# A change to a kernel

A Trainium2 kernel in raw Bass. Each change is traced through the code before it is run; then its result is given, and at the end why.

## The inputs

From the reference program:

~~~python
D_MODEL = 1024
BATCH = 1
SEQ = 256
DEPTH = 1
POOL_WINDOWS = (2, 4, 8, 16)
POOL_WIDTH = D_MODEL // 2
POOL_GROUP = POOL_WIDTH // len(POOL_WINDOWS)
HEAD_DIM = 64
N_HEADS = (D_MODEL // 2) // HEAD_DIM
N_KV_HEADS = 2
ATTN_WIDTH = N_HEADS * HEAD_DIM
KV_WIDTH = N_KV_HEADS * HEAD_DIM
WINDOW = 128
BLOCK = 128
ROPE_THETA = 500000.0
ROT_DIM = HEAD_DIM // 4
MIX_WIDTH = POOL_WIDTH + ATTN_WIDTH
IN_WIDTH = POOL_WIDTH + ATTN_WIDTH + 2 * KV_WIDTH
D_FF = 2816
EPS = 1e-6
NEG_INF = -1e30
CHUNK = 64
Q_BLOCK = 128
N_MEM = 256
SSD_HEADS = 16
SSD_HEAD_DIM = 64
SSD_D_INNER = SSD_HEADS * SSD_HEAD_DIM
SSD_GROUPS = 4
SSD_STATE = 128
SSD_CONV = 4
SSD_XBC = SSD_D_INNER + 2 * SSD_GROUPS * SSD_STATE
MLA_HEADS = 16
MLA_Q_RANK = 384
MLA_KV_RANK = 256
MLA_NOPE = 64
MLA_ROPE = 32
MLA_V = 64
ROPE_THETA_2 = 10000.0
MIX_WIDTH_2 = SSD_D_INNER + MLA_HEADS * MLA_V
IN_SSD = SSD_D_INNER + SSD_XBC + SSD_HEADS
IN_MLA = MLA_Q_RANK + MLA_KV_RANK + MLA_ROPE
MEM_HEADS = 4
def setup_inputs(seed=0):
    out = dict(first_inputs(seed))
    for name, value in second_inputs(seed + 1).items():
        if name != "x":
            out[name + "_2"] = value
    return out
def setup_inputs(seed=0):
    import zlib
    import numpy as np
    out = dict(_drawn_inputs(seed))
    spreads = {}
    factors = {'sinks': 5.391,
     'ffn2_post': 3.181,
     'norm_mix_w_2': 4.384,
     'ssd_conv_b_2': 8.0,
     'ssd_norm_w_2': 6.729,
     'mla_q_norm_w_2': 8.0,
     'mla_kv_norm_w_2': 8.0,
     'norm_memx_w_2': 8.0,
     'norm_mem_w_2': 8.0,
     'norm_ffn_w_2': 6.183,
     'ffn_conv_b_2': 26.319,
     'norm_final_w_2': 22.069,
     'ssd_d_2': 24.293}
    for name, (base, spread) in spreads.items():
        noise = np.random.default_rng([zlib.crc32(name.encode()), seed]).standard_normal(out[name].shape)
        drawn = base * np.exp(spread * noise) if base else spread * noise
        out[name] = __import__('jax').numpy.asarray(drawn.astype(out[name].dtype))
    for name, factor in factors.items():
        out[name] = (out[name] * factor).astype(out[name].dtype)
    return out
~~~

## The kernel

This version passes the check below. Parts that the changes do not touch are left out, as marked.

~~~python
from contextlib import ExitStack
import numpy as np
import concourse.bass as bass
from concourse import mybir
F32 = mybir.dt.float32
F32R = mybir.dt.float32r
BF16 = mybir.dt.bfloat16
I32 = mybir.dt.int32
ACT = mybir.ActivationFunctionType
ALU = mybir.AluOpType
AX = mybir.AxisListType
P = 128
TT = 2
S = TT * P
D = 1024
KT = D // P
DFF = 2816
EPS = 1e-6
# ... lines 19 to 23 left out
SH, SP_, SG, SN = 16, 64, 4, 128
# ... lines 25 to 33 left out
FC = 256
NCH = DFF // FC
RING = 3
UW = 2048
LAYERS = [("f0", 3 * NCH), ("win", 5), ("wout", 4), ("f1", 3 * NCH), ("in2", 15), ("qup", 3),
          ("kvup", 2), ("out_ssd", 4), ("out_mla", 4), ("mk", 4), ("mv", 4), ("mq", 4), ("mo", 4),
          ("f2", 3 * NCH)]
U0, _n = {}, 0
for _name, _k in LAYERS:
# ... lines 43 to 48 stand in the diff
NIDX = {n: i for i, (n, _) in enumerate(NORMS)}
BY_TILE = ("f0", "win", "f1", "in2", "f2")
TILE_ENDS = ("f0", "wout", "f1", "mo", "f2")
SCALE_FIRST = ("wout", "out_ssd", "mk", "mq")
GROUPS = [("swa", g, (1, 2), 4, HD) for g in range(2)] + [("mla", g, (1, 2), 4, MV) for g in range(4)] \
    + [("mem", g, (2, 2), 2, MEMD) for g in range(2)]
ROWS, _at = {}, {0: 0, 1: 0, 2: 0, 3: 0}
for _name, _tile, _k in [("mix_pre", 0, 8), ("ffn2_pre", 0, 8), ("norm_mix_w_2", 0, 8),
# ... lines 57 to 75 left out
C_ID, C_TRI, C_GT, C_BAND, C_MASK, C_FREQ = 0, 128, 256, 384, 384 + 4 * 384, 384 + 4 * 384 + 256
NFREQ = ROT1 // 2 + ROT2 // 2
C_N = C_FREQ + NFREQ
def constants():
# ... lines 80 to 85 left out
    for g, w in enumerate(POOL_WINDOWS):
        m = ((t[:, None] <= t[None, :]) & (t[:, None] > t[None, :] - w)) / np.minimum(t + 1, w)[None, :]
        m = m - np.eye(S)
        at = C_BAND + g * 384
# ... lines 90 to 93 left out
    f1 = THETA1 ** (-np.arange(0, ROT1, 2) / ROT1)
# ... lines 95 to 102 left out
def two_blocks(nc, a, consts, mla_rows, out):
    with ExitStack() as ctx:
        def sb(name, shape, dt=F32):
            return ctx.enter_context(nc.sbuf_tensor(name, shape, dt))
        def sem(name):
            return ctx.enter_context(nc.semaphore(name))
        raw = [sb(f"raw{i}", [P, UW]) for i in range(RING)]
        w_hi = [sb(f"w_hi{i}", [P, UW], F32R) for i in range(RING)]
        w_lo = [sb(f"w_lo{i}", [P, UW], F32R) for i in range(RING)]
        X = sb("X", [P, TT, D])
        xs = sb("xs", [P, TT, D])
        xT_hi = sb("xT_hi", [P, KT, S], F32R)
        xT_lo = sb("xT_lo", [P, KT, S], F32R)
        hT_hi = sb("hT_hi", [P, 2, S], F32R)
        hT_lo = sb("hT_lo", [P, 2, S], F32R)
# ... lines 118 to 129 left out
        post_ssq = sb("post_ssq", [P, TT])
        half_ssq = sb("half_ssq", [P, TT, 2])
        post_rstd = sb("post_rstd", [P, TT])
# ... lines 133 to 144 left out
        sink_exp = sb("sink_exp", [P, 2, TT, 4])
        p_sum = sb("p_sum", [P, 2, TT, 4])
        den = sb("den", [P, 2, TT, 4])
        rec = sb("rec", [P, 2, TT, 4])
# ... lines 149 to 154 stand in the diff
            if len(dims) == 2:
                return v.rearrange("p (a b) -> p a b", a=dims[0])
            if len(dims) == 3:
# ... lines 158 to 195 left out
        PROB = {"swa": (9728, 12800, 1536), "mla": (4448, 9568, 1536), "mem": (12288, 14336, 1024)}
        def prob(gi):
            at, _, n = PROB[GROUPS[gi][0]]
            return view(at + gi % 2 * n, n)
        def prob_T(gi):
            _, at, n = PROB[GROUPS[gi][0]]
            return view(at + gi % 2 * n, n)
        ps = ctx.enter_context(nc.psum_tensor("ps", [P, 8, 512], F32))
        dn = ps[:, 4:8, :].rearrange("p (t h) n -> p t (h n)", t=TT)
# ... lines 205 to 216 left out
        weights_in = [sem(f"weights_in{i}") for i in range(RING)]
        (rounded, resid, unit_used) = map(sem, ("rounded", "resid", "unit_used"))
        x_in = [sem(f"x_in{t}") for t in range(TT)]
        (small_in, pos_in, ident_in, rows_in, gain_in, mem_in, mask_rows_in, out_written) = map(sem, (
            "small_in", "pos_in", "ident_in", "rows_in", "gain_in", "mem_in", "mask_rows_in", "out_written"))
        (cols_ps, cols_ready, consts_bf, half_ready) = map(sem, ("cols_ps", "cols_ready", "consts_bf", "half_ready"))
        (ang_ready, trig_ready) = map(sem, ("ang_ready", "trig_ready"))
        (ssq_done, rstd_done, scaled, xt_ps, xt_hi, xt_lo) = map(sem, (
# ... lines 225 to 237 stand in the diff
            "rope1_done", "k_pad_done", "qT1_ps", "kT1_ps", "qT1_ready", "kT1_ready"))
        (sc_ps, negm_ready, p_ready, pT_ps, pT_ready, o_ps, o_ready) = map(sem, (
            "sc_ps", "negm_ready", "p_ready", "pT_ps", "pT_ready", "o_ps", "o_ready"))
        (in2_act, in2_dve, xbT_ps, conv_first, conv_tap, xbc_ready) = map(sem, (
            "in2_act", "in2_dve", "xbT_ps", "conv_first", "conv_tap", "xbc_ready"))
        (dt_arg, dt_exp, adt_ready, dt_ready, cum_ps, cum_exp, cb_ps, cbm_ready) = map(sem, (
            "dt_arg", "dt_exp", "adt_ready", "dt_ready", "cum_ps", "cum_exp", "cb_ps", "cbm_ready"))
        off_read, side_added = sem("off_read"), sem("side_added")
        (xs_ps, xs_tok_ready, xdt_ready, skip_ready, xd_end_ready, steps_ready, dm_ps, dm_exp, dm_masked, y_ps,
         off_ps, y_ready) = map(sem, ("xs_ps", "xs_tok_ready", "xdt_ready", "skip_ready", "xd_end_ready",
                                      "steps_ready", "dm_ps", "dm_exp", "dm_masked", "y_ps", "off_ps", "y_ready"))
        (q2_act, q2_dve, kv_ps, kv_act, kv_dve, k_rope_done, k_rope_spread, rope2_done, mT_ps, mT_act,
         mT_dve) = map(sem, ("q2_act", "q2_dve", "kv_ps", "kv_act", "kv_dve", "k_rope_done",
                             "k_rope_spread", "rope2_done", "mT_ps", "mT_act", "mT_dve"))
        (m_act, m_dve, m3_ps, m3_act, m3_dve) = map(sem, ("m_act", "m_dve", "m3_ps", "m3_act", "m3_dve"))
        (act_step, dve_step, pool_step) = map(sem, ("act_step", "dve_step", "pool_step"))
        def kt_of(name):
            parts = dict(NORMS)[name]
            return -(-sum(parts) // P) if parts else KT
        def kts(name, k=0):
            i = NIDX[name]
            return sum(kt_of(n) * (TT if n in BY_TILE else 1) for n, _ in NORMS[:i]) + k
        def turn_at(name, t, k):
            b = (4 + 2 * t, 5 + 2 * t, 2, 3)[k // 2]
            return ps[:, b, k % 2 * P:k % 2 * P + P]
        REAL = [n for n, p in NORMS if p]
        def parts_done(name):
            return sum(TT * len(dict(NORMS)[n]) for n in REAL[:REAL.index(name) + 1])
        END = {name: U0[name] + n for name, n in LAYERS}
        TURN_BANK = {n: 4 if n in ("f0", "win", "f1", "in2", "f2") else 0 for n, _ in NORMS}
        XU = ["f0", "wout", "f1", "out_ssd", "out_mla", "mo", "f2"]
        POST = ["f0", "wout", "f1", "final"]
        POST_SCALE = {"f0": 2.0, "wout": 1.0, "f1": 2.0, "final": 1.0}
        XS_OF = {"f0": 0, "win": 1, "f1": 2, "in2": 3, "mq": 5, "f2": 6}
        def hT_n(fc):
# ... lines 273 to 278 stand in the diff
            if U0["qup"] <= u < U0["kvup"]:
                return 3 * 512
            return UW
        mem_parts = {"f0": [X], "win": [X], "f1": [X], "in2": [X], "mq": [X], "f2": [X], "mk": [xs],
                     "wout": [pool_y, o1], "out_ssd": [y_ssd[:, :, g * 256:(g + 1) * 256] for g in range(4)],
# ... lines 284 to 293 left out
        def _(sp):
            def load(k, dst_src, c=0):
                if not isinstance(c, int) or k + 3 * c >= RING:
                    sp.wait_ge(resid, 3 * c + (k - RING + 1))
                for dst, src in dst_src:
                    sp.dma_start(dst, src).then_inc(weights_in[k % RING], 16)
# ... lines 300 to 342 left out
            two_row_tiles("wout", a["w_out"][0])
# ... lines 344 to 364 left out
            two_row_tiles("mo", a["w_mem_o_2"][0])
            feed_forward("f2", a["w_ffn_up_2"][0], a["w_ffn_down_2"][0])
            for t in range(TT):
                sp.wait_ge(x_ready, 2 * len(XU) + t + 1)
                sp.dma_start(out[0].rearrange("(t p) n -> p t n", p=P)[:, t, :], xs[:, t, :]).then_inc(out_written, 16)
            sp.wait_ge(out_written, 16 * TT)
        @block.scalar
        def _(act):
# ... lines 373 to 378 left out
            act.dma_start(rows_f0[:, :], a["ffn1_pre"][0].rearrange("(r n) -> r n", n=P)).then_inc(ident_in, 16)
            def split(k, c=0):
                if isinstance(c, int) and k + 3 * c >= UNITS:
# ... lines 382 to 390 stand in the diff
                act.activation(w_hi[0][:, UW // 2:UW], raw[0][:, UW // 2:UW], ACT.Copy).then_inc(rounded, 1)
            def squares(name, tiles=range(TT)):
                parts = dict(NORMS)[name]
                if parts:
                    for i, src in enumerate(mem_parts[name]):
                        n, at = parts[i], sum(parts[:i])
                        for t in tiles:
                            if name in BY_TILE:
                                if XS_OF[name]:
                                    act.wait_ge(x_ready, 2 * XS_OF[name] - 1 + t)
                                else:
                                    act.wait_ge(x_in[t], 16)
                            elif name in XS_OF:
                                act.wait_ge(x_ready, 2 * XS_OF[name])
                            dst = xs[:, t, at:at + n]
                            if name == "mk":
                                dst = junk[:, :]
                                act.wait_ge(post_ssq_done, 4 * POST.index("f1") + 4)
# ... lines 409 to 411 left out
            def turned(name, first, n):
                parts = dict(NORMS)[name]
                for k in range(first, first + n):
                    act.wait_ge(xt_ps, kts(name, min(k // 2 * 2 + 2, kt_of(name))))
                    src = ps[:, TURN_BANK[name] + k // 2, k % 2 * S:k % 2 * S + S]
                    if parts:
                        g = col(GAIN[name]) + k
                        act.activation(xT_hi[:, k, :], src, ACT.Copy, scale=cols[:, g:g + 1]).then_inc(xt_hi, 1)
                    else:
                        act.activation(xT_hi[:, k, :], src, ACT.Copy).then_inc(xt_hi, 1)
# ... lines 422 to 424 left out
            def turned_tile(name, t):
                for k in range(KT):
                    if k % 2 == 0:
                        act.wait_ge(xt_ps, kts(name, t * KT + k + 2))
                    g = col(GAIN[name]) + k
                    act.activation(xT_hi[:, k, t * P:t * P + P], turn_at(name, t, k), ACT.Copy,
                                   scale=cols[:, g:g + 1]).then_inc(xt_hi, 1)
            def norm_by_tile(name):
                for t in range(TT):
                    turned_tile(name, t)
                    squares(name, (t,))
            def post(name):
                i = POST.index(name)
                src = X if name == "final" else dn
# ... lines 439 to 454 stand in the diff
                        continue
                    if 2 * i + t:
                        act.wait_ge(post_ssq_done, 4 * i + t)
                    act.activation(junk[:, :], src[:, t, :], ACT.Square, scale=POST_SCALE[name] * float(D) ** -0.5,
                                   accum_out=half_ssq[:, t, 0:1]).then_inc(post_ssq_done, 1)
            def rstd_is(name):
                act.wait_ge(rstd_done, REAL.index(name) + 1)
            def chunk(f, conv, k, c, peeled):
                j = c if peeled is None else 0
                fc = f * NCH + (peeled if peeled is not None else 2)
# ... lines 465 to 470 stand in the diff
                    else:
                        act.wait_ge(unit_used, 3 * j + (k + 2))
                    if conv:
                        act.activation(act_in[:, t, :], ps[:, t, :], ACT.Copy, scale=rstd[:, t, 0:1]).then_inc(u_ready, 1)
                    else:
# ... lines 476 to 482 stand in the diff
                    act.wait_ge(uT_ps, j + (n + 1))
                    act.wait_ge(taps_ready, j + (n + 1))
                    for q in range(4):
                        act.activation(conv_y[:, q, :], ps[:, 2 + q // 2, q % 2 * S:q % 2 * S + S], ACT.Identity,
                                       bias=conv_now[:, 6 + q // 2, q % 2:q % 2 + 1],
                                       scale=conv_now[:, 4 + q // 2, q % 2:q % 2 + 1]).then_inc(tap2, 1)
                    act.wait_ge(tap0, 4 * j + (4 * n + 4))
                    act.activation(silu_g[:, :, :], conv_y[:, 0:2, :], ACT.Silu).then_inc(conv_silu, 1)
                    act.wait_ge(conv_s, j + (n + 1))
                    if peeled == NCH - 1:
                        act.wait_ge(unit_used, k + 3)
                    act.activation(hT_hi[:, :, :], act_s[:, :, :], ACT.Copy).then_inc(hT_hi_done, 1)
                elif peeled == NCH - 1:
                    for t in range(TT):
                        act.wait_ge(end_hT_ps, TT * f + t + 1)
                        act.activation(hT_half(hT_hi, t), hT_half(ps[:, 2, :].rearrange("p (q n) -> p q n", q=2), t),
                                       ACT.Copy).then_inc(end_hT_hi, 1)
                else:
                    act.wait_ge(hT_ps, j + (hT_n(fc) + 1))
                    act.activation(hT_hi[:, :, :].rearrange("p a b -> p (a b)"), ps[:, 2, :],
                                   ACT.Copy).then_inc(hT_hi_done, 1)
            def feed_forward(f, conv):
                name = f"f{f}"
                u = U0[name]
                if f == 0:
                    act.wait_ge(cols_ps, 1)
                    act.activation(cols[:, COL_F0:COL_F0 + KT], ps[:, 3, 0:KT], ACT.Copy).then_inc(cols_ready, 1)
                    act.wait_ge(cols_ready, 1)
                if f == 0:
                    turned_tile(name, 0)
                    split_first()
                    squares(name, (0,))
                    split(1)
                    turned_tile(name, 1)
                    squares(name, (1,))
                else:
                    norm_by_tile(name)
# ... lines 520 to 535 stand in the diff
            def exps(gi):
                kind, g, nk, hg, dv = GROUPS[gi]
                scale = {"swa": HD ** -0.5, "mla": QK ** -0.5, "mem": MEMD ** -0.5}[kind]
                at = 0
# ... lines 540 to 802 left out
        def _(dve):
# ... lines 804 to 808 left out
            TTn = nc.vector.tensor_tensor
            STT = nc.vector.scalar_tensor_tensor
            def scale_rows(dst, src, factor):
                return nc.vector.tensor_scalar(dst, src, factor, None, ALU.mult)
            def split(k, c=0):
                if isinstance(c, int) and k + 3 * c >= UNITS:
# ... lines 815 to 821 stand in the diff
                TTn(w_lo[0][:, 0:UW // 2], raw[0][:, 0:UW // 2], w_hi[0][:, 0:UW // 2].bitcast(F32),
                    ALU.subtract).then_inc(first_resid, 1)
                dve.wait_ge(rounded, 1)
                TTn(w_lo[0][:, UW // 2:UW], raw[0][:, UW // 2:UW], w_hi[0][:, UW // 2:UW].bitcast(F32),
                    ALU.subtract).then_inc(resid, 1)
            def rstd_is(name):
                dve.wait_ge(rstd_done, REAL.index(name) + 1)
            def scaled_input(name):
                parts = dict(NORMS)[name]
                if name in SCALE_FIRST:
                    rstd_is(name)
                    at = 0
# ... lines 834 to 839 left out
            def turned(name, first, n):
                parts = dict(NORMS)[name]
                for k in range(first, first + n):
                    dve.wait_ge(xt_hi, kts(name, min(k // 2 * 2 + 2, kt_of(name))))
                    src = ps[:, TURN_BANK[name] + k // 2, k % 2 * S:k % 2 * S + S]
                    hi = xT_hi[:, k, :].bitcast(F32)
                    if parts:
                        g = col(GAIN[name]) + k
                        STT(out=xT_lo[:, k, :], in0=src, scalar=cols[:, g:g + 1], in1=hi, op0=ALU.mult,
                            op1=ALU.subtract).then_inc(xt_lo, 1)
                    else:
                        TTn(xT_lo[:, k, :], src, hi, ALU.subtract).then_inc(xt_lo, 1)
# ... lines 852 to 854 left out
            def turned_tile(name, t, first=0, n=KT):
                for k in range(first, first + n):
                    if k % 2 == 0:
                        dve.wait_ge(xt_hi, kts(name, t * KT + k + 2))
# ... lines 859 to 908 stand in the diff
                        STT(out=act_s[:, t, :], in0=ps[:, t, FC:2 * FC], scalar=rstd[:, t, 0:1], in1=silu_g[:, t, :],
# ... lines 910 to 916 stand in the diff
                    for tap, first_done in ((1, tap2), (0, tap1)):
                        back = 2 - tap
                        for q in range(4):
                            dve.wait_ge(first_done, 4 * j + (4 * n + (q // 2 * 2 + 1 if tap == 1 else q) + 1))
                            src = ps[:, 2 + q // 2, q % 2 * S:q % 2 * S + S]
                            STT(out=conv_y[:, q, back:S], in0=src[:, 0:S - back],
                                scalar=conv_now[:, 2 * tap + q // 2, q % 2:q % 2 + 1], in1=conv_y[:, q, back:S],
                                op0=ALU.mult, op1=ALU.add).then_inc(tap1 if tap == 1 else tap0, 1)
                    dve.wait_ge(conv_silu, j + (n + 1))
                    TTn(act_s[:, :, :], silu_g[:, :, :], conv_y[:, 2:4, :], ALU.mult).then_inc(conv_s, 1)
                    dve.wait_ge(hT_hi_done, j + (hT_n(fc) + 1))
                    TTn(hT_lo[:, :, :], act_s[:, :, :], hT_hi[:, :, :].bitcast(F32), ALU.subtract).then_inc(hT_lo_done, 1)
                elif peeled == NCH - 1:
                    for t in range(TT):
                        dve.wait_ge(end_hT_hi, TT * f + t + 1)
                        TTn(hT_half(hT_lo, t), hT_half(ps[:, 2, :].rearrange("p (q n) -> p q n", q=2), t),
                            hT_half(hT_hi, t).bitcast(F32), ALU.subtract).then_inc(end_hT_lo, 1)
                else:
                    dve.wait_ge(hT_hi_done, j + (hT_n(fc) + 1))
                    TTn(hT_lo[:, :, :].rearrange("p a b -> p (a b)"), ps[:, 2, :],
                        hT_hi[:, :, :].rearrange("p a b -> p (a b)").bitcast(F32), ALU.subtract).then_inc(hT_lo_done, 1)
# ... lines 938 to 968 left out
            def feed_forward(f, conv):
                name = f"f{f}"
                u = U0[name]
                if f == 0:
                    dve.wait_ge(cols_ready, 1)
                    turned_tile(name, 0)
                    split_first()
                    split(1)
# ... lines 977 to 991 stand in the diff
            def row_max(gi):
                kind, g, nk, hg, dv = GROUPS[gi]
                scale = {"swa": HD ** -0.5, "mla": QK ** -0.5, "mem": MEMD ** -0.5}[kind]
                at, b = 0, gi % 2
                for t in range(TT):
                    n = nk[t] * P
                    dve.wait_ge(sc_ps, 2 * gi + t + 1)
                    link(nc.vector.tensor_reduce(mx[:, t, 0:hg], banks(0, 3)[:, at:at + hg * n].rearrange(
                        "p (h n) -> p h n", h=hg), AX.X, ALU.max))
                    if kind == "swa":
# ... lines 1002 to 1004 left out
                        TTn(sink_arg[:, b, t, :], sinks, neg_max[:, b, t, :], ALU.add).then_inc(negm_ready, 1)
# ... lines 1006 to 1237 left out
            add_tile("mo", 0)
            add_tile("mo", 1)
# ... lines 1240 to 1244 left out
            for t in range(TT):
                dve.wait_ge(post_ssq_done, 4 * POST.index("final") + t + 1)
                nc.vector.tensor_scalar(post_ssq[:, t:t + 1], half_ssq[:, t, 0:1], EPS * POST_SCALE["final"] ** 2, None,
                                        ALU.add).then_inc(post_sum_done, 1)
            dve.wait_ge(gain_in, 64)
            for t in range(TT):
                dve.wait_ge(post_rstd_done, 2 * POST.index("final") + t + 1)
                STT(out=xs[:, t, :], in0=X[:, t, :], scalar=post_rstd[:, t:t + 1], in1=gain_row[:, :],
                    op0=ALU.mult, op1=ALU.mult).then_inc(x_ready, 1)
        @block.tensor
        def _(pe):
            def product(out_, lhs, rhs, first, last, **kw):
                (lh, ll), (rh, rl) = lhs, rhs
                pe.matmul(out_, lh, rh, start=first, stop=False, **kw)
                pe.matmul(out_, lh, rl, start=False, stop=False, **kw)
                return pe.matmul(out_, ll, rh, start=False, stop=last, **kw)
# ... lines 1261 to 1267 stand in the diff
                src = {"out_mla": o2, "mo": o3, "mla": tail[:, :, T_Q:T_Q + QR + KVR]}.get(name, xs if name in SCALE_FIRST else X)
                for t in range(TT):
                    if name in XS_OF and src is X:
                        if XS_OF[name]:
                            pe.wait_ge(x_ready, 2 * XS_OF[name] - (1 - t if name != "f2" else 0))
                        else:
                            pe.wait_ge(x_in[t], 16)
                    for k in range(first, first + (n or kt_of(name))):
                        ins = pe.transpose(ps[:, TURN_BANK[name] + k // 2, k % 2 * S + t * P:k % 2 * S + t * P + P],
                                           src[:, t, k * P:k * P + P], ident)
                        if t == 1:
                            ins.then_inc(xt_ps, 1)
            def xT_there(name, k):
# ... lines 1281 to 1291 stand in the diff
                        pe.wait_ge(xt_lo, kts(name, KT))
                    pe.transpose(turn_at(name, t, k), X[:, t, k * P:k * P + P], ident).then_inc(xt_ps, 1)
            def first_chunk(name, k, done0=None):
                for t in range(TT):
                    for half in range(2):
                        if t == 0 and half == 0:
                            turn_tile(name, 0)
                        if t == 0 and half == 1:
                            turn_tile(name, 1)
                        for r in range(4):
                            if k == 0 and half == 0 and t == 0 and r < 2:
                                pe.wait_ge(first_resid, 1)
                            elif t == 0:
                                pe.wait_ge(resid, k + half + 1)
                            pe.wait_ge(xt_lo, kts(name, t * KT + 4 * half + r + 1))
                            last = product(ps[:, t, :], xT(4 * half + r, t), wt(k + half, 512 * r, 512),
                                           half == 0 and r == 0, half == 1 and r == 3)
                        if t == 1:
                            last.then_inc(unit_used, 1)
                        elif half == 1 and done0 is not None:
                            last.then_inc(done0, 1)
            def by_rows(name, i):
                k = U0[name] + i
                pe.wait_ge(resid, k + 1)
                for r in range(2):
# ... lines 1317 to 1327 stand in the diff
                        for h in range(2):
                            last = product(dn[:, t, 512 * h:512 * h + 512], xT(2 * i + r, t),
                                           wt(k, 1024 * r + 512 * h, 512), i == 0 and r == 0, i == 3 and r == 1)
                last.then_inc(unit_used, 1)
# ... lines 1332 to 1334 left out
            def turned_result(name):
                for i in range(4):
                    k = U0[name] + i
                    pe.wait_ge(resid, k + 1)
# ... lines 1339 to 1348 left out
            def chunk(k, b, n=512):
                for half in range(2):
                    pe.wait_ge(resid, k + half + 1)
                    for t in range(TT):
                        for r in range(4):
                            last = product(ps[:, b + t, 0:n], xT(4 * half + r, t), wt(k + half, n * r, n),
                                           half == 0 and r == 0, half == 1 and r == 3)
                    last.then_inc(unit_used, 1)
            def narrow(k, b, nk, at, n, stride, end=True):
                pe.wait_ge(resid, k + 1)
# ... lines 1359 to 1362 left out
            def gate_up(k, j, between=None):
                for half in range(2):
                    pe.wait_ge(resid, 3 * j + (k + half + 1))
                    for t in range(TT):
                        if between is not None and half == 0 and t == 1:
                            between()
                        for r in range(4):
                            last = product(ps[:, t, :], xT(4 * half + r, t), wt(k + half, 512 * r, 512),
                                           half == 0 and r == 0, half == 1 and r == 3)
# ... lines 1372 to 1394 stand in the diff
                if t:
                    pe.wait_ge(end_hT_lo, TT * f + 1)
                for q in range(2):
                    last = pe.transpose(ps[:, 2, q * S + t * P:q * S + t * P + P], act_s[:, t, q * P:q * P + P], ident)
                last.then_inc(end_hT_ps, 1)
            def turn(f, conv, j, c):
                if conv:
# ... lines 1402 to 1407 left out
                else:
                    for t in range(TT):
                        pe.wait_ge(s_ready, 2 * j + (2 * (f * NCH + c) + t + 1))
# ... lines 1411 to 1414 left out
            def small_columns():
                pe.wait_ge(rows_in, 16 * (len(ROWS) + 3))
                for i, n in enumerate(ROW_TILES):
                    last = pe.transpose(ps[:, 3, COL_AT[i]:COL_AT[i] + n], rows[0:n, i, :], ident_n(n))
                last.then_inc(cols_ps, 1)
            def feed_forward(f, conv):
                name = f"f{f}"
                u = U0[name]
                n_hT = hT_n(f * NCH)
                first_chunk(name, u, gu_ps)
                if conv:
                    turn(f, conv, 0, 0)
                    gate_up(u + 2, 0)
                else:
                    pe.wait_ge(s_ready, 2 * f * NCH + 1)
# ... lines 1430 to 1441 stand in the diff
                    pe.wait_ge(hT_lo_done, n_hT + NCH - 1)
                    turn(f, conv, 0, NCH - 1)
                    down(k9, 0, n_hT + NCH - 1, False)
# ... lines 1445 to 1460 stand in the diff
                    pe.wait_ge(p_ready, 2 * gi)
                at = 0
                for t in range(TT):
                    n = nk[t] * P
                    keys = slice(0, n)
                    if kind == "swa":
                        per = 512 // n
                        for b in range(hg // per):
                            out_ = banks(0, 3)[:, at + 512 * b:at + 512 * b + 512].rearrange("p (h n) -> p h n", h=per)
# ... lines 1470 to 1547 left out
            for g in range(4):
                at = C_BAND + 384 * g
# ... lines 1550 to 1632 left out
            for i in range(2 * SG):
# ... lines 1634 to 1639 left out
                for h in range(4):
                    at = (4 * g + h) * SP_
# ... lines 1642 to 1723 left out
def kernel(**inputs):
# ... lines 1725 to 1733 left out
    for name, v in zip(("shape_constants", "mla_mask_rows"), constants()):
        arrays[name] = v
        fixed.append(nc.dram_tensor(name, v.shape, F32, kind="ExternalInput").ap())
# ... lines 1737 to 1740 left out
~~~

## The check

Each version is built for the chip and then run in the instruction-level simulator with its race detector on. The run must end, and the outputs must be finite and agree with the reference within bounds. A version can fail by a data race, a semaphore race, a deadlock, NaN or inf, wrong values, a read of memory that it has not written, or a refusal by the build. The simulator fills memory that was never written with NaN and refuses most reads of bytes that still belong to an earlier tile.

## Change 1, to the kernel above

~~~diff
--- before.py
+++ after.py
@@ -43,6 +43,12 @@
     U0[_name] = _n
     _n += _k
 UNITS = _n
+SPARE = {}
+for _name in ("f0", "wout", "f1", "mo"):
+    _end = U0[_name] + dict(LAYERS)[_name]
+    SPARE[_end - 2], SPARE[_end - 1] = RING, RING + 1
+HOME = {u: SPARE.get(u, (u - sum(v < u for v in SPARE)) % RING) for u in range(UNITS)}
+HOME_BEFORE = {u: max((v for v in range(u) if HOME[v] == HOME[u]), default=None) for u in range(UNITS)}
 NORMS = [("f0", (1024,)), ("win", (1024,)), ("wout", (512, 512)), ("f1", (1024,)), ("in2", (1024,)),
          ("mla", (QR, KVR)), ("out_ssd", (256,) * 4), ("out_mla", None), ("mk", (1024,)),
          ("mq", (1024,)), ("mo", None), ("f2", (1024,))]
@@ -149,6 +155,11 @@
         conv_now = sb("conv_now", [P, 8, 2])
         k_rope = sb("k_rope", [P, TT, ROPE])
         sm = sb("sm", [P, 12, TT * SH])
+        with ExitStack() as under_arena:
+            under_arena.enter_context(nc.sbuf_tensor("below_spare", [P, 10592], F32))
+            for i in range(2):
+                w_hi.append(under_arena.enter_context(nc.sbuf_tensor(f"spare_hi{i}", [P, UW], F32R)))
+                w_lo.append(under_arena.enter_context(nc.sbuf_tensor(f"spare_lo{i}", [P, UW], F32R)))
         arena = sb("arena", [P, 18784])
         def view(at, *dims):
             v = arena[:, at:at + int(np.prod(dims))]
@@ -225,13 +236,13 @@
             "ssq_done", "rstd_done", "scaled", "xt_ps", "xt_hi", "xt_lo"))
         (gu_ps, silu_done, s_ready, hT_ps, hT_hi_done, hT_lo_done) = map(sem, (
             "gu_ps", "silu_done", "s_ready", "hT_ps", "hT_hi_done", "hT_lo_done"))
-        (end_hT_ps, end_hT_hi, end_hT_lo, tile0_done) = map(sem, (
-            "end_hT_ps", "end_hT_hi", "end_hT_lo", "tile0_done"))
+        (end_hT_ps, end_hT_hi, end_hT_lo, half_done) = map(sem, (
+            "end_hT_ps", "end_hT_hi", "end_hT_lo", "half_done"))
         (first_rounded, first_resid) = map(sem, ("first_rounded", "first_resid"))
         (u_ready, uT_ps, taps_ready, tap2, tap1, tap0, conv_silu, conv_s) = map(sem, (
             "u_ready", "uT_ps", "taps_ready", "tap2", "tap1", "tap0", "conv_silu", "conv_s"))
-        (post_ssq_done, post_sum_done, post_rstd_done, post_t, x_ready) = map(sem, (
-            "post_ssq_done", "post_sum_done", "post_rstd_done", "post_t", "x_ready"))
+        (post_ssq_done, post_sum_done, post_rstd_done, post_t, x_half, x_ready) = map(sem, (
+            "post_ssq_done", "post_sum_done", "post_rstd_done", "post_t", "x_half", "x_ready"))
         (z1_act, z1_dve, dT_ps, dT_ready, pool_ps, pool_ready) = map(sem, (
             "z1_act", "z1_dve", "dT_ps", "dT_ready", "pool_ps", "pool_ready"))
         (rope1_done, k_pad_done, qT1_ps, kT1_ps, qT1_ready, kT1_ready) = map(sem, (
@@ -273,6 +284,11 @@
             return fc - min(fc // NCH, 2)
         def hT_half(tile, t):
             return tile[:, :, t * P:t * P + P]
+        def half_is_done(engine, name, t, h):
+            if t and h:
+                engine.wait_ge(unit_used, END[name])
+            else:
+                engine.wait_ge(half_done, 3 * TILE_ENDS.index(name) + 2 * t + h + 1)
         def width(u):
             if u == U0["in2"] + 10:
                 return 8 * (IN2 - 3584)
@@ -382,9 +398,9 @@
                     return
                 n = width(k) if isinstance(c, int) else UW
                 act.wait_ge(weights_in[k % RING], 32 * c + 32 * (k // RING + 1))
-                if not isinstance(c, int) or k + 3 * c >= RING:
-                    act.wait_ge(unit_used, 3 * c + (k - RING + 1))
-                act.activation(w_hi[k % RING][:, 0:n], raw[k % RING][:, 0:n], ACT.Copy).then_inc(rounded, 1)
+                if HOME_BEFORE[k] is not None:
+                    act.wait_ge(unit_used, 3 * c + (HOME_BEFORE[k] + 1))
+                act.activation(w_hi[HOME[k]][:, 0:n], raw[k % RING][:, 0:n], ACT.Copy).then_inc(rounded, 1)
             def split_first():
                 act.wait_ge(weights_in[0], 32)
                 act.activation(w_hi[0][:, 0:UW // 2], raw[0][:, 0:UW // 2], ACT.Copy).then_inc(first_rounded, 1)
@@ -439,16 +455,11 @@
                 for t in range(TT):
                     if name == "final":
                         act.wait_ge(x_ready, 2 * len(XU) - 1 + t)
-                    elif t == 0:
-                        act.wait_ge(tile0_done, TILE_ENDS.index(name) + 1)
-                    else:
-                        act.wait_ge(unit_used, END[name])
                     if name != "final":
                         for h in range(2):
+                            half_is_done(act, name, t, h)
                             if 4 * i + 2 * t + h:
                                 act.wait_ge(post_ssq_done, 4 * i + 2 * t + h)
-                            if h:
-                                act.wait_ge(post_t, 2 * (2 * i + t) + 1)
                             act.activation(junk[:, 512 * h:512 * h + 512], ps[:, 4 + 2 * t + h, :], ACT.Square,
                                            scale=POST_SCALE[name] * float(D) ** -0.5,
                                            accum_out=half_ssq[:, t, h:h + 1]).then_inc(post_ssq_done, 1)
@@ -465,6 +476,8 @@
                 split(k + 2, j)
                 if peeled != 0 or conv:
                     split(k + 3, j)
+                if peeled == NCH - 1:
+                    split(k + 4)
                 for t in range(TT):
                     if t == 0:
                         act.wait_ge(gu_ps, j + (fc + 1))
@@ -476,7 +489,9 @@
                         act.activation(silu_g[:, t, :], ps[:, t, 0:FC], ACT.Silu, scale=rstd[:, t, 0:1]).then_inc(silu_done, 1)
                 if peeled == 0 and not conv:
                     split(k + 3, j)
-                if peeled != 0:
+                if peeled == NCH - 1:
+                    split(k + 5)
+                elif peeled != 0:
                     split(k + 4, j)
                 if conv:
                     n = fc - 2 * NCH
@@ -520,16 +535,15 @@
                 rstd_is(name)
                 chunk(f, conv, u, 0, 0)
                 chunk(f, conv, u + 2, 0, 1)
+                with act.Fori(0, NCH - 3) as j:
+                    chunk(f, conv, u + 5, j, None)
                 if f == 0:
                     act.wait_ge(cols_ps, 2)
                     act.activation(cols[:, 0:NCOLS], ps[:, 3, 0:NCOLS], ACT.Copy).then_inc(cols_ready, 1)
                     act.wait_ge(ang_ready, 1)
                     act.activation(trig[:, :, :, :], ang[:, :, :, :], ACT.Sin).then_inc(trig_ready, 1)
                     act.wait_ge(cols_ready, 2)
-                with act.Fori(0, NCH - 3) as j:
-                    chunk(f, conv, u + 5, j, None)
                 chunk(f, conv, u + 3 * NCH - 4, 0, NCH - 1)
-                split(u + 3 * NCH + 1)
             def dense(name, units):
                 for i in range(units):
                     split(U0[name] + i + 2)
@@ -815,7 +829,7 @@
                     return
                 n = width(k) if isinstance(c, int) else UW
                 dve.wait_ge(rounded, 3 * c + (k + 1))
-                TTn(w_lo[k % RING][:, 0:n], raw[k % RING][:, 0:n], w_hi[k % RING][:, 0:n].bitcast(F32),
+                TTn(w_lo[HOME[k]][:, 0:n], raw[k % RING][:, 0:n], w_hi[HOME[k]][:, 0:n].bitcast(F32),
                     ALU.subtract).then_inc(resid, 1)
             def split_first():
                 dve.wait_ge(first_rounded, 1)
@@ -859,50 +873,50 @@
                     g = col(GAIN[name]) + k
                     STT(out=xT_lo[:, k, t * P:t * P + P], in0=turn_at(name, t, k), scalar=cols[:, g:g + 1],
                         in1=xT_hi[:, k, t * P:t * P + P].bitcast(F32), op0=ALU.mult, op1=ALU.subtract).then_inc(xt_lo, 1)
-            def tile_done(name, t):
-                if t == 0:
-                    dve.wait_ge(tile0_done, TILE_ENDS.index(name) + 1)
-                else:
-                    dve.wait_ge(unit_used, END[name])
             def times_gain(name, t):
                 i = POST.index(name)
-                tile_done(name, t)
-                for h in (1, 0):
+                for h in range(2):
+                    n = 4 * i + 2 * t + h + 1
+                    dve.wait_ge(post_ssq_done, n)
+                    if h:
+                        STT(out=post_ssq[:, t:t + 1], in0=half_ssq[:, t, 0:1], scalar=EPS * POST_SCALE[name] ** 2,
+                            in1=half_ssq[:, t, 1:2], op0=ALU.add, op1=ALU.add).then_inc(post_sum_done, 1)
                     c = slice(512 * h, 512 * h + 512)
-                    if h == 0:
-                        dve.wait_ge(post_ssq_done, 4 * i + 2 * t + 1)
                     TTn(xs[:, t, c], ps[:, 4 + 2 * t + h, :], gain_row[:, c], ALU.mult).then_inc(post_t, 1)
-                dve.wait_ge(post_ssq_done, 4 * i + 2 * t + 2)
-                STT(out=post_ssq[:, t:t + 1], in0=half_ssq[:, t, 0:1], scalar=EPS * POST_SCALE[name] ** 2,
-                    in1=half_ssq[:, t, 1:2], op0=ALU.add, op1=ALU.add).then_inc(post_sum_done, 1)
             def into_x(name, t):
                 i = POST.index(name)
                 dve.wait_ge(post_t, 4 * i + 2 * t + 2)
                 dve.wait_ge(post_rstd_done, 2 * i + t + 1)
-                STT(out=X[:, t, :], in0=xs[:, t, :], scalar=post_rstd[:, t:t + 1], in1=X[:, t, :], op0=ALU.mult,
-                    op1=ALU.add).then_inc(x_ready, 1)
+                for h in range(2):
+                    c = slice(512 * h, 512 * h + 512)
+                    STT(out=X[:, t, c], in0=xs[:, t, c], scalar=post_rstd[:, t:t + 1], in1=X[:, t, c], op0=ALU.mult,
+                        op1=ALU.add).then_inc(x_ready if h else x_half, 1)
             def post_and_norm(name, after):
                 dve.wait_ge(gain_in, 16 * (POST.index(name) + 1))
                 times_gain(name, 0)
                 into_x(name, 0)
+                turned_tile(after, 0, 0, 4)
                 times_gain(name, 1)
-                turned_tile(after, 0, 0, 4)
+                turned_tile(after, 0, 4, 4)
                 into_x(name, 1)
-                turned_tile(after, 0, 4, 4)
                 turned_tile(after, 1)
             def add_to_x(name):
                 dve.wait_ge(unit_used, END[name])
                 for t in range(TT):
                     TTn(X[:, t, :], dn[:, t, :], X[:, t, :], ALU.add).then_inc(x_ready, 1)
             def add_tile(name, t):
-                tile_done(name, t)
-                TTn(X[:, t, :], dn[:, t, :], X[:, t, :], ALU.add).then_inc(x_ready, 1)
+                for h in range(2):
+                    half_is_done(dve, name, t, h)
+                    c = slice(512 * h, 512 * h + 512)
+                    TTn(X[:, t, c], dn[:, t, c], X[:, t, c], ALU.add).then_inc(x_ready if h else x_half, 1)
             def chunk(f, conv, k, c, peeled):
                 j = c if peeled is None else 0
                 fc = f * NCH + (peeled if peeled is not None else 2)
                 split(k + 2, j)
                 if peeled != 0 or conv:
                     split(k + 3, j)
+                if peeled == NCH - 1:
+                    split(k + 4)
                 if not conv:
                     for t in range(TT):
                         dve.wait_ge(silu_done, 2 * j + (2 * fc + t + 1))
@@ -910,7 +924,9 @@
                             op0=ALU.mult, op1=ALU.mult).then_inc(s_ready, 1)
                 if peeled == 0 and not conv:
                     split(k + 3, j)
-                if peeled != 0:
+                if peeled == NCH - 1:
+                    split(k + 5)
+                elif peeled != 0:
                     split(k + 4, j)
                 if conv:
                     n = fc - 2 * NCH
@@ -977,15 +993,13 @@
                     turned_tile(name, 1)
                 rstd_is(name)
                 chunk(f, conv, u, 0, 0)
+                chunk(f, conv, u + 2, 0, 1)
+                with dve.Fori(0, NCH - 3) as j:
+                    chunk(f, conv, u + 5, j, None)
                 if f == 0:
                     angles()
-                chunk(f, conv, u + 2, 0, 1)
-                if f == 0:
                     dve.wait_ge(cols_ready, 2)
-                with dve.Fori(0, NCH - 3) as j:
-                    chunk(f, conv, u + 5, j, None)
                 chunk(f, conv, u + 3 * NCH - 4, 0, NCH - 1)
-                split(u + 3 * NCH + 1)
             def dense(name, units):
                 for i in range(units):
                     split(U0[name] + i + 2)
@@ -1261,7 +1275,7 @@
             def xT(k, t):
                 return xT_hi[:, k, t * P:t * P + P], xT_lo[:, k, t * P:t * P + P]
             def wt(k, at, n):
-                return w_hi[k % RING][:, at:at + n], w_lo[k % RING][:, at:at + n]
+                return w_hi[HOME[k]][:, at:at + n], w_lo[HOME[k]][:, at:at + n]
             def norm(name, first=0, n=None):
                 if name in SCALE_FIRST and first == 0:
                     pe.wait_ge(scaled, SCALE_FIRST.index(name) + 1)
@@ -1281,11 +1295,13 @@
                 if name in NIDX:
                     pe.wait_ge(xt_lo, kts(name, k + 1))
             def turn_tile(name, t):
-                if XS_OF[name]:
-                    pe.wait_ge(x_ready, 2 * XS_OF[name] - 1 + t)
-                else:
-                    pe.wait_ge(x_in[t], 16)
                 for k in range(KT):
+                    if k == 0 and not XS_OF[name]:
+                        pe.wait_ge(x_in[t], 16)
+                    elif k == 0:
+                        pe.wait_ge(x_half, 2 * BY_TILE.index(name) - 1 + t)
+                    elif k == 4 and XS_OF[name]:
+                        pe.wait_ge(x_ready, 2 * XS_OF[name] - 1 + t)
                     if name == "f0" and t == 0 and k == 4:
                         pe.wait_ge(cols_ready, 1)
                     if t == 1 and k == 4:
@@ -1317,11 +1333,11 @@
                     xT_there(name, 2 * i + r)
                 if name in TILE_ENDS and i == 3:
                     for t in range(TT):
-                        for r in range(2):
-                            for h in range(2):
+                        for h in range(2):
+                            for r in range(2):
                                 last = product(dn[:, t, 512 * h:512 * h + 512], xT(2 * i + r, t),
                                                wt(k, 1024 * r + 512 * h, 512), False, r == 1)
-                        last.then_inc(unit_used if t else tile0_done, 1)
+                            last.then_inc(unit_used if t and h else half_done, 1)
                     return
                 for r in range(2):
                     for t in range(TT):
@@ -1372,23 +1388,27 @@
                         if half == 1 and t == 0:
                             last.then_inc(gu_ps, 1)
                     last.then_inc(unit_used, 1)
-            def down_part(k, r, t, first, final):
+            def down_part(k, r, t, first):
                 for h in range(2):
                     last = product(dn[:, t, 512 * h:512 * h + 512],
                                    (hT_hi[:, r, t * P:t * P + P], hT_lo[:, r, t * P:t * P + P]),
-                                   wt(k, 1024 * r + 512 * h, 512), first and r == 0, final and r == 1)
+                                   wt(k, 1024 * r + 512 * h, 512), first and r == 0, False)
                 return last
+            def down_half(k, r, t, h):
+                return product(dn[:, t, 512 * h:512 * h + 512],
+                               (hT_hi[:, r, t * P:t * P + P], hT_lo[:, r, t * P:t * P + P]),
+                               wt(k, 1024 * r + 512 * h, 512), False, r == 1)
             def down(k, j, n_hT, first):
                 pe.wait_ge(hT_lo_done, j + n_hT)
                 pe.wait_ge(resid, 3 * j + (k + 1))
                 for r in range(2):
                     for t in range(TT):
-                        last = down_part(k, r, t, first, False)
+                        last = down_part(k, r, t, first)
                 last.then_inc(unit_used, 1)
-            def down_tile(k, t, final):
+            def down_tile(k, t):
                 pe.wait_ge(resid, k + 1)
                 for r in range(2):
-                    last = down_part(k, r, t, False, final)
+                    last = down_part(k, r, t, False)
                 return last
             def end_turn(f, t):
                 pe.wait_ge(s_ready, 2 * (f * NCH + NCH - 1) + t + 1)
@@ -1430,12 +1450,12 @@
                     gate_up(u + 2, 0, lambda: turn(f, conv, 0, 0))
                 down(u + 4, 0, n_hT + 1, True)
                 turn(f, conv, 0, 1)
-                if f == 0:
-                    small_columns()
                 with pe.Fori(0, NCH - 3) as j:
                     gate_up(u + 5, j)
                     down(u + 7, j, n_hT + 2, False)
                     turn(f, conv, j, 2)
+                if f == 0:
+                    small_columns()
                 gate_up(u + 3 * NCH - 4, 0)
                 k9, k10 = u + 3 * NCH - 2, u + 3 * NCH - 1
                 if conv:
@@ -1445,16 +1465,19 @@
                     pe.wait_ge(hT_lo_done, n_hT + NCH)
                 else:
                     pe.wait_ge(hT_lo_done, n_hT + NCH - 1)
-                    down_tile(k9, 0, False)
+                    down_tile(k9, 0)
                     end_turn(f, 0)
-                    last = down_tile(k9, 1, False)
+                    last = down_tile(k9, 1)
                     last.then_inc(unit_used, 1)
                     end_turn(f, 1)
                 for t in range(TT):
                     if not conv:
                         pe.wait_ge(end_hT_lo, TT * f + t + 1)
-                    last = down_tile(k10, t, True)
-                    last.then_inc(unit_used if t else tile0_done, 1)
+                    pe.wait_ge(resid, k10 + 1)
+                    for h in range(2):
+                        for r in range(2):
+                            last = down_half(k10, r, t, h)
+                        last.then_inc(unit_used if t and h else half_done, 1)
             def scores(gi):
                 kind, g, nk, hg, dv = GROUPS[gi]
                 if gi and GROUPS[gi - 1][0] == kind:
~~~

### Trace

1. Hunks in order.
- Tables: SPARE, HOME and HOME_BEFORE move the last two units of f0, wout, f1 and mo to homes 3 and 4.
- Allocation: four [P, 2048] tensors after a 10592-word pad, popped before `arena`, so they alias arena words 10592 to 18784.
- Semaphores: `tile0_done` becomes `half_done`; `x_half` is new; `half_is_done` is added.
- ACT: the split waits, `post`, two earlier splits, and the f0 cols/trig block moved past the loop.
- DVE: the split homes, `times_gain`, `into_x`, `post_and_norm`, `add_tile`, and `angles` moved.
- PE: `wt`, the waits of `turn_tile`, the r/h order in `by_rows`, `down_half`, and `small_columns` moved.

2. Do homes hold inside a Fori? NCH = 11, so f0 is units 0 to 32 with spares 31 and 32. The loop at k = 5 splits k+2 to k+4 for j = 0 to 7, units 7 to 30, and no spare is among them. HOME steps by three within a layer, and HOME_BEFORE[7] = 4 gives `unit_used >= 3j + 5`, the ring distance. For f1, u = 42 and four spares lie below, so its homes are shifted but periodic. The loop addressing is right.

3. Does an early split deadlock? The last f0 chunk has k = 29. `split(k + 4)` is unit 33, home (33-2)%3 = 1, and its previous user is 28, so `unit_used >= 29`. Unit 28 is the `down` of loop trip 7, issued before gate_up(29). `split(k + 5)` is unit 34, home 2, previous user 29, used by gate_up. It sits after the silus, which wait on `gu_ps` and `unit_used`. In f2 both calls return at UNITS. No cycle shows there.

4. Alias sizes: 10592 + 4*2048 = 18784, the arena's length, so nothing runs past it. In f0 HOME_BEFORE is None for 31 and 32, hence no `unit_used` wait. ACT passes `cols_ready 2` and issues its Sin before that chunk, and DVE has run `angles`. The swa and mem probability ranges (9728 to 15872, 12288 to 16384) overlap the spares of wout and mo. The calls that place splits 40 and 41, and mo's, after attention are left out, as are the other arena views. This stays undecided and is not counted as a fault.

5. `small_columns` after the loop writes bank 3. The f0 loop uses banks 0, 1, 2 and 4 to 7, and ACT's copy waits on `cols_ps 2`. PE's following gate_up needs units 29 and 30, rounded in loop trip 7. ACT is waiting on PE there, while PE needs nothing from ACT beyond the loop. The move is live.

6. `half_done` counts: three increments per layer, (t,h) = (0,0), (0,1), (1,0), and the fourth goes to `unit_used`. The waits are 3*index + 1, 2, 3, and END for the fourth. The new order, h outside r, still adds r = 0 and r = 1 into a bank whose group is open from earlier units. Sums and counts agree.

7. `post` and `times_gain`: ACT squares bank 4+2t+h; DVE waits `post_ssq_done` 4i+2t+h+1 before reading that bank. ACT may then be on the next bank, so no two engines share one. `post_ssq` is computed after both halves' squares. The removed ACT wait on `post_t` was the opposite ordering, which this replaces.

8. `post_and_norm` puts turned_tile(after, 0, 0, 4) before times_gain(name, 1). Could ACT be stuck on DVE? In `post` ACT waits only on `half_done`, `unit_used` and its own `post_ssq_done`; it goes on to the turned tiles without DVE's tile-1 sum. PE's first eight transposes need only tile 0 of X. No cycle.

9. `x_half` counts: f0, wout, f1 and mo each add two. The waits 2*index - 1 + t are 1,2 for win, 3,4 for f1, 5,6 for in2 and 7,8 for f2. The values fit. The question is what each value guarantees, since the whole-tile `x_ready` wait before k = 0 is gone.

10. `turn_at` gives banks (4+2t, 5+2t, 2, 3)[k//2]. For t = 0, k = 0,1 go to bank 4 and k = 2,3 to bank 5, while `dn` tile 0 is bank 4 (h = 0) and bank 5 (h = 1). After a post layer, `x_half` comes from `into_x`, which waits `post_t >= 4i+2t+2`: both products have read banks 4 and 5, and the ACT squares precede them. That path is safe.

11. After mo the increment comes from `add_tile`. For t = 0: h = 0 waits half_done 10, adds dn[:, 0, 0:512] (bank 4), and increments `x_half` to 7. Then h = 1 waits half_done 11, reads dn[:, 0, 512:1024] (bank 5), and increments `x_ready` to 11. PE in turn_tile("f2", 0) waits `x_half >= 7` at k = 0 and writes bank 4 at k = 0,1. At k = 2 it writes ps[:, 5, 0:128] with no further wait. `x_ready >= 11` is waited on only at k = 4. So PE's write and DVE's read of bank 5, same bytes, have nothing between them.

12. Can another line close it? `first_chunk` calls `turn_tile` before its `resid` and `xt_lo` waits, and feed_forward calls `first_chunk` first. The half_done increments order PE before DVE, not the reverse. PE still has tile 1 of mo to multiply, so DVE is probably done in time, but that is duration and no ordering. The Trainium skill's PSUM page says the chip does not arbitrate a bank touched by two engines, and asks for a semaphore guard by bank.

13. Tile 1 for comparison: turn_tile("f2", 1) comes after PE has waited on `xt_lo` of tile 0. DVE produces that after add_tile("mo", 1) in its FIFO, so bank 7 has been read. Only bank 5 is exposed.

14. Forecast: counts, homes and visible waits hold elsewhere. The fault met first is the unordered bank 5 pair between mo's `add_tile` and f2's `turn_tile`, present on every schedule as a missing order, and a race detector should report it. The arena aliases remain a smaller unseen risk of the same kind.

Verdict before the run: it fails with a data race (chance of passing: 12 in 100).

### Result

The version failed with a data race.

~~~text
PsumBankConflict: PSUM bank conflict (core 0): DVE READ(ps) and the earlier PE WRITE(ps) both use PSUM bank 5, partitions 0-31, and nothing orders them: the earlier instruction is PE instruction #3889 and engine DVE is only synchronized with PE instructions through #3873.
Prior Instruction I-6059 :  PE Matmult out=[dt.float32@ps_set+2688:[[4096, 128], [1, 128]]] in=[dt.float32@cst_set:[[2200, 128], [1, 128]], dt.float32@X_set+384:[[2048, 128], [1, 128]]] start_tensor_calc=True stop_tensor_calc=True is_transpose=True tile_size=(128, 128) tile_position=(0, 0)  update:S[xt_ps]++1
Current Instruction I-2599 : DVE TensorTensor wait:S[half_done]>=11 out=[dt.float32@X_set+512:[[2048, 128], [1, 512]]] in=[dt.float32@ps_set+2560:[[4096, 128], [1, 512]], dt.float32@X_set+512:[[2048, 128], [1, 512]]] op=AluOpType.add  update:S[x_ready]++1
~~~

## Trying a fix

Steps 10 and 11 found this fault. PE's f2 transpose at `ps_set+2688` and DVE's mo add at `half_done>=11` share bank 5. `turn_tile` must wait for `x_ready` before k = 2 in f2; step 10 clears the post layers, whose `x_half` already follows both reads.

~~~diff
--- before.py
+++ after.py
@@ -1301,5 +1301,5 @@
                     elif k == 0:
                         pe.wait_ge(x_half, 2 * BY_TILE.index(name) - 1 + t)
-                    elif k == 4 and XS_OF[name]:
+                    elif k == (2 if name == "f2" else 4) and XS_OF[name]:
                         pe.wait_ge(x_ready, 2 * XS_OF[name] - 1 + t)
                     if name == "f0" and t == 0 and k == 4:
~~~

For f2, PE now waits `x_ready >= 11` before its first write to bank 5, and only the add that read that bank raises it to 11. Tile 1 gets 12 likewise before bank 7. `add_tile` needs only PE work already issued, so no cycle forms, and k = 4 onward stays covered. No count or space changes. The left-out lines around the spares aliased with `arena` remain the main risk of a second fault. Chance of passing: 77 in 100.

The patched version passed the check.

The run confirms the order that f2 tile 0 needed before bank 5; the patched version was not run on a chip. The patch cures the fault. It gives up the overlap of tile 0's transposes k = 2, 3 with the second half of mo's add, while k = 0, 1 still start on `x_half`. For tile 1 the earlier wait adds no order, since step 13 had bank 7 covered.

## Why change 1 failed

The rule, from the message and the PSUM page: a TensorE write and a VectorE read that touch one bank in the same 32-partition quadrant need an order between them. Both accesses here cover all 128 partitions. Before the change, `turn_tile` waited for `x_ready` before k = 0, and one add had by then read both banks of the tile.

By the PSUM page the chip does not arbitrate: an overlap raises `PSUM_COLLISION` and mostly gives the reader wrong data. A transpose that lands before the read overwrites part of the sum. Whether they overlap in time on a chip was not run.

The trace in hindsight. Step 11 decided it, with 12 ruling out another ordering line. It traced k = 2, at 0:128 of bank 5; the message names k = 3, at 128:256, same cause. Recounted, `half_done` 11, `x_half` 7 and `x_ready` 11 hold. Step 4 left the arena aliases open because of left-out lines; the patched version leaves them alone and passes, which settles them for the simulator only. Step 12's "probably done in time" was a guess about duration that the run did not bear out: the message calls the PE write the earlier access and the DVE read the current one. The verdict did not rest on that guess.

To carry over. When a whole-tile wait is split into halves, check that the first half's signal, or another wait, also orders the earlier accesses to whatever the consumer then writes, for PSUM by bank and quadrant, and not just its inputs. Here the first half of X was ready, but the read of bank 5 was not ordered before the write.
